# A change to a kernel

A Trainium2 kernel in raw Bass. Each change is traced through the code before it is run; then its result is given, and at the end why.

## The inputs

From the reference program:

~~~python
D_MODEL = 1024
BATCH = 1
SEQ = 512
DEPTH = 1
DEC_BATCH = 8
DEC_SEQ = 1
PAST_LEN = 4096
PAGE_SIZE = 128
NSA_HEADS = 8
NSA_KV_HEADS = 2
NSA_GROUP = NSA_HEADS // NSA_KV_HEADS
NSA_HEAD_DIM = 64
NSA_WIDTH = NSA_HEADS * NSA_HEAD_DIM
NSA_KV_WIDTH = NSA_KV_HEADS * 2 * NSA_HEAD_DIM
ROT_DIM = NSA_HEAD_DIM // 4
ROPE_THETA = 500000.0
CMP_BLOCK = 32
SEL_BLOCK = 64
SEL_RATIO = SEL_BLOCK // CMP_BLOCK
N_SELECT = 16
WINDOW = 512
NSA_QBLOCK = 32
NSA_SCALE = NSA_HEAD_DIM ** -0.5
MLA_HEADS = 8
MLA_Q_LORA = 384
MLA_KV_LORA = 256
MLA_NOPE = 64
MLA_ROPE = 32
MLA_V = 64
MLA_WIDTH = MLA_HEADS * MLA_V
MLA_ROPE_THETA = 10000.0
MLA_QBLOCK = 128
MLA_SCALE = (MLA_NOPE + MLA_ROPE) ** -0.5
RMS_EPS = 1e-6
NEG_INF = -1e30
FORCE_SCORE = 1e4
IN_SPLITS = (NSA_WIDTH, NSA_KV_WIDTH, NSA_KV_WIDTH, NSA_KV_WIDTH, 3 * NSA_HEADS, NSA_WIDTH,
             MLA_Q_LORA, MLA_KV_LORA, MLA_ROPE, MLA_WIDTH, D_MODEL, D_MODEL)
IN_WIDTH = sum(IN_SPLITS)
def setup_inputs(seed: int = 0) -> dict:
    key = jax.random.key(seed)
    ks = jax.random.split(key, 24)
    n_pages = PAST_LEN // PAGE_SIZE
    n_used = DEC_BATCH * n_pages
    n_phys = n_used + max(1, n_used // 4)
    win_len = min(WINDOW, PAST_LEN)
    def nrm(k, shape, scale):
        return scale * jax.random.normal(k, shape, jnp.float32)
    kvrow = (NSA_KV_HEADS, 2, NSA_HEAD_DIM)
    return {
        "x_prompt": nrm(ks[0], (BATCH, SEQ, D_MODEL), 1.0),
        "x_sample": nrm(ks[1], (DEC_BATCH, DEC_SEQ, D_MODEL), 1.0),
        "cache_nsa_cmp": nrm(ks[2], (DEPTH, n_phys, PAGE_SIZE) + kvrow, 1.0),
        "cache_nsa_slc": nrm(ks[3], (DEPTH, n_phys, PAGE_SIZE) + kvrow, 1.0),
        "cache_mla_latent": nrm(ks[4], (DEPTH, n_phys, PAGE_SIZE, MLA_KV_LORA), 1.0),
        "cache_mla_krope": nrm(ks[5], (DEPTH, n_phys, PAGE_SIZE, MLA_ROPE), 1.0),
        "state_nsa_win": nrm(ks[6], (DEPTH, DEC_BATCH, win_len) + kvrow, 1.0),
        "page_table": jax.random.permutation(ks[7], n_phys)[:n_used].reshape(DEC_BATCH, n_pages).astype(jnp.int32),
        "norm_pre": 1.0 + nrm(ks[8], (DEPTH, D_MODEL), 0.05),
        "w_in": nrm(ks[9], (DEPTH, D_MODEL, IN_WIDTH), D_MODEL ** -0.5),
        "pe_cmp": nrm(ks[10], (DEPTH, CMP_BLOCK) + kvrow, 0.1),
        "q_norm": 1.0 + nrm(ks[11], (DEPTH, MLA_Q_LORA), 0.05),
        "w_q_up": nrm(ks[12], (DEPTH, MLA_Q_LORA, MLA_HEADS, MLA_NOPE + MLA_ROPE), MLA_Q_LORA ** -0.5),
        "kv_norm": 1.0 + nrm(ks[13], (DEPTH, MLA_KV_LORA), 0.05),
        "w_kv_up": nrm(ks[14], (DEPTH, MLA_KV_LORA, MLA_HEADS, MLA_NOPE + MLA_V), MLA_KV_LORA ** -0.5),
        "w_proj_a": nrm(ks[15], (DEPTH, NSA_WIDTH, D_MODEL), NSA_WIDTH ** -0.5),
        "w_proj_b": nrm(ks[16], (DEPTH, MLA_WIDTH, D_MODEL), MLA_WIDTH ** -0.5),
        "w_out": nrm(ks[17], (DEPTH, D_MODEL, D_MODEL), D_MODEL ** -0.5),
        "norm_post": 1.0 + nrm(ks[18], (DEPTH, D_MODEL), 0.05),
    }
def setup_inputs(seed=0):
    import zlib
    import numpy as np
    out = dict(_drawn_inputs(seed))
    spreads = {}
    factors = {}
    for name, (base, spread) in spreads.items():
        noise = np.random.default_rng([zlib.crc32(name.encode()), seed]).standard_normal(out[name].shape)
        drawn = base * np.exp(spread * noise) if base else spread * noise
        out[name] = __import__('jax').numpy.asarray(drawn.astype(out[name].dtype))
    for name, factor in factors.items():
        out[name] = (out[name] * factor).astype(out[name].dtype)
    return out
~~~

## The kernel

This version passes the check below. Parts that the changes do not touch are left out, as marked.

~~~python
from contextlib import ExitStack
import numpy as np
import concourse.bass as bass
from concourse import mybir
F32 = mybir.dt.float32
BF16 = mybir.dt.bfloat16
I32 = mybir.dt.int32
U32 = mybir.dt.uint32
ALU = mybir.AluOpType
ACT = mybir.ActivationFunctionType
AX_X = mybir.AxisListType.X
P = 128
D_MODEL = 1024
SEQ = 512
DEC = 8
# ... lines 16 to 28 left out
TILES = SEQ // P
KM = D_MODEL // P
TOK = SEQ + DEC
C_Q, C_KS, C_KW, C_VS, C_VW = 0, 512, 640, 768, 896
C_KC, C_VC, C_GN, C_QD, C_CD, C_KR = 1024, 1152, 1280, 1304, 1688, 1944
W_ATTN = 1976
NG = 4
GW = W_ATTN // NG
JOB = 4096
RING = 3
# ... lines 39 to 135 left out
def build(nc, t):
    ctx = ExitStack()
    with ctx:
        def sb(name, words, dt=F32):
            return ctx.enter_context(nc.sbuf_tensor(name, [P, words], dt))
        class Sems:
            def __init__(self):
                self.made = {}
            def __getitem__(self, name):
                if name not in self.made:
# ... lines 146 to 151 stand in the diff
        ring = sb("ring", RING * JOB)
        W = sb("W", NG * 8 * GW)
        XG = sb("XG", KM * TOK + 24)
        OA = sb("OA", 5 * 512)
        OB = sb("OB", 5 * 512)
        VV = sb("VV", TILES * 256)
        KRR = sb("KRR", RING * 256)
# ... lines 159 to 162 left out
        bank = [ctx.enter_context(nc.psum_tensor(f"bank{i}", [P, 512], F32)) for i in range(8)]
        def C(name, lo=0, width=None, rows=P):
            off, _, w = CST[name]
            return cst[0:rows, off + lo:off + (w if width is None else lo + width)]
# ... lines 167 to 177 left out
        ss5, v5, rs5, rt5 = c_(5), c_(5), c_(5), c_(5)
# ... lines 179 to 188 left out
        od1, oC64, oS64, qmd = c_(64), c_(64), c_(64), c_(64)
# ... lines 190 to 193 left out
        KcT, VcD, mpe, petile = c_(8 * P), c_(8 * P), c_(256), c_(256)
        c_ = Carve(OA, 2560)
        ctmp, PcZ, scD, pcD = c_(256), c_(512), c_(P), c_(P)
# ... lines 197 to 202 stand in the diff
        QZw, Pd, PTd, NMp, RSp = c_(256), c_(512), c_(512), c_(96), c_(96)
        qTraw = qmT[:, 0:2048]
        tmpA, tA, tB, sq2, VcBD = kmT[:, 0:1536], kmT[:, 1536:2048], kmT[:, 2048:2560], kmT[:, 3584:4096], PTd
        rsdiag, ones = kmT[:, 2560:3080], kmT[:, 3080:3208]
        c_ = Carve(XG, 4160)
        qdnT, cT, Sc, pcP, kcBD, vcs, cs32 = c_(3 * TOK), c_(2 * TOK), c_(512), c_(512), c_(64), c_(P), c_(96)
# ... lines 209 to 225 left out
        H = XG[:, 0:4096]
        zsq = Pb[1]
        YD = projD[:, 0:1024]
        N_STORED = 16 * 8
        J_CMP, J_W1, J_W2, J_WIN, J_SLC, J_MLA = 0, 16, 17, 18, 20, 24
# ... lines 231 to 235 left out
        def slot_of(n):
            if n < J_SLC:
                return n % RING
            if n < J_TAIL:
                return (2, 3, 0, 1)[(n - J_SLC) % 4]
# ... lines 241 to 247 stand in the diff
                return 4
            if n < J_TAIL:
                return 8
            return 1 if n in (J_WO0, J_WO1, J_X) else 2
        def slot_sem(n):
            gathered = n < J_W1 or J_SLC <= n < J_MLA
            return f"slot{slot_of(n)}_" + ("gathered" if gathered else "landed")
        landed, total, before, held = {}, {}, {}, {}
        for n in range(N_JOBS):
            total[slot_sem(n)] = total.get(slot_sem(n), 0) + 16 * dmas_of(n)
            landed[n] = total[slot_sem(n)]
            before[n] = held.get(slot_of(n))
            held[slot_of(n)] = n
        def job(n):
            return slot[slot_of(n)]
        def job_landed(eng, n):
            eng.wait_ge(S[slot_sem(n)], landed[n])
# ... lines 265 to 307 left out
        last_tile = {z[1]: v for v, z in enumerate(ztiles)}
        halves = [(z[0], z[2], hf) for z in ztiles for hf in range(2)]
        def evictor(kind):
            return "act" if kind in ("ma", "mb") else "dve"
        def z_evicted(eng, v, hf):
# ... lines 313 to 324 stand in the diff
                eng.wait_ge(S["mv_ps"], m - J_MLA + 1)
            else:
                eng.wait_ge(S["z_ps"], 2 * last_tile[m] + 2)
# ... lines 328 to 342 left out
        def _(sp):
# ... lines 344 to 349 left out
            for k in range(0, KM, 2):
                sp.dma_start(XG[:, k * TOK:(k + 2) * TOK], t["xT"][:, k * TOK:(k + 2) * TOK]).then_inc(S[f"xT_in{k // 2}"], 16)
                for k2 in (k, k + 1):
# ... lines 353 to 359 stand in the diff
            sp.dma_start(qnorm, t["q_norm"]).then_inc(S["vec_in"], 16)
            sp.dma_start(kvn, t["kv_norm"].broadcast_to([P, 256])).then_inc(S["vec_in"], 16)
            slot_free(sp, J_W1)
            sp.dma_start(job(J_W1)[:, 0:3072], t["w_qup"]).then_inc(S[slot_sem(J_W1)], 16)
            sp.dma_start(job(J_W1)[:, 3072:4096], t["w_k"]).then_inc(S[slot_sem(J_W1)], 16)
            slot_free(sp, J_W2)
            sp.dma_start(job(J_W2)[:, 0:1024], t["w_v"]).then_inc(S[slot_sem(J_W2)], 16)
            sp.dma_start(job(J_W2)[0:64, 1024:3072], t["w_kT"]).then_inc(S[slot_sem(J_W2)], 16)
            sp.dma_start(job(J_W2)[:, 3072:3072 + TOK], t["const"][:, NC_CST:NC_CST + TOK]).then_inc(S[slot_sem(J_W2)], 16)
            sp.dma_start(t["o_win"][:, 0:WINDOW - 1, :], t["win"][:, 1:WINDOW, :]).then_inc(S["win_moved"], 16)
            for r in range(2):
                n = J_WIN + r
                slot_free(sp, n)
                for j in range(4):
                    dst = job(n)[:, j * 1024:(j + 1) * 1024].rearrange("p (r c) -> p r c", r=4)
                    sp.dma_start(dst, t["win"][4 * r + j].rearrange("(r p) c -> p r c", p=P)).then_inc(S[slot_sem(n)], 16)
            n_phys = t["latent"].shape[0]
            for n in range(J_MLA, J_TAIL):
                slot_free(sp, n)
                at = 128 + (n - J_MLA) * 8
                with ExitStack() as regs:
                    page_regs = [regs.enter_context(sp.register(f"page{n}_{q}")) for q in range(8)]
                    sp.load(page_regs, pti[0:1, at:at + 8])
                    for q in range(8):
                        page = nc.snap(page_regs[q], engines=[mybir.EngineType.SP], min_val=0, max_val=n_phys - 1)
                        sp.dma_start(job(n)[:, q * 512:(q + 1) * 512], t["latent"][bass.ds(page, 1)].rearrange("a p n -> (a p) n")).then_inc(S[slot_sem(n)], 16)
            def weights(n, src, lo=0, hi=JOB):
                sp.dma_start(job(n)[:, lo:hi], src).then_inc(S[slot_sem(n)], 16)
# ... lines 388 to 397 left out
            sp.dma_start(XG[:, 0:KM * TOK], t["xT"]).then_inc(S["x2_in"], 16)
# ... lines 399 to 411 left out
            sp.dma_start(job(J_X).rearrange("p (t c) -> p t c", t=TILES), t["x"][0:SEQ].rearrange("(t p) c -> p t c", p=P)).then_inc(S["xend_in"], 16)
            sp.wait_ge(S["z_ps"], 2 * tile_no["pa", 7] + 2)
            sp.dma_start(OA[0:DEC, 0:D_MODEL], t["x"][SEQ:TOK]).then_inc(S["xend_in"], 16)
            sp.dma_start(OB[:, 0:D_MODEL], t["norm_post"].broadcast_to([P, D_MODEL])).then_inc(S["xend_in"], 16)
            for tl in range(5):
# ... lines 417 to 419 left out
                else:
                    sp.dma_start(t["o_y"][SEQ:TOK], YD[0:DEC]).then_inc(S["y_out"], 16)
# ... lines 422 to 425 left out
        def _(pool):
            pool.wait_ge(S["pe_zero"], 1)
            pool.dma_start(petile[0:CMP_BLOCK], t["pe"]).then_inc(S["pe_in"], 16)
            def gather(dst, src, col, sem):
                pool.indirect_dma_start(out=dst, out_offset=None, in_=src,
# ... lines 431 to 440 stand in the diff
            pool.dma_start(t["o_win"][:, WINDOW - 1, 0:P], projD[0:DEC, C_KW:C_KW + P]).then_inc(S["stored"], 16)
            pool.dma_start(t["o_win"][:, WINDOW - 1, P:2 * P], projD[0:DEC, C_VW:C_VW + P]).then_inc(S["stored"], 16)
            pool.dma_start(t["o_kr"][0:SEQ].rearrange("(t p) c -> p t c", p=P), pP[:, :, C_KR:W_ATTN]).then_inc(S["stored"], 16)
            pool.dma_start(t["o_kr"][SEQ:TOK], projD[0:DEC, C_KR:W_ATTN]).then_inc(S["stored"], 16)
            pool.wait_ge(S["cn"], 1)
            pool.dma_start(t["o_c"][0:SEQ].rearrange("(t p) c -> p t c", p=P), pP[:, :, C_CD:C_KR]).then_inc(S["stored"], 16)
            pool.dma_start(t["o_c"][SEQ:TOK], projD[0:DEC, C_CD:C_KR]).then_inc(S["stored"], 16)
            pool.wait_ge(S["stored"], N_STORED)
            pool.engine_nop().then_inc(S["kv_stored"], 1)
            pool.wait_ge(S["idxs"], 1)
            for r in range(4):
# ... lines 452 to 455 left out
                for j in range(4):
                    gather(job(n)[:, j * 1024:(j + 1) * 1024], t["slc"], 96 + 4 * r + j, S[slot_sem(n)])
# ... lines 458 to 464 left out
        def group_copied(eng, n):
            eng.wait_ge(S["group_by_act" if n % 2 == 0 else "group_by_dve"], n // 2 + 1)
# ... lines 467 to 493 left out
        def _(pe):
            ident = C("ident")
            pe.wait_ge(S["cst_first"], 16)
            pe.wait_ge(S["ptf"], 3)
            pe.matmul(bank[7][:, 0:32], C("exp8", rows=8), ptf[0:8, 0:32], start=True, stop=True)
            for i2 in range(2):
# ... lines 500 to 508 stand in the diff
                    pe.wait_ge(S["idx"], 2)
                if b >= 1:
                    pe.wait_ge(S["kct"], b)
                pe.transpose(bank[7][:, 0:P], ctmp[:, (b % 2) * P:(b % 2) * P + P], ident).then_inc(S["kct_ps"], 1)
            def project(u):
                half, tl = divmod(u, 4)
                if u >= 2:
                    pe.wait_ge(S["p1_act"], u - 1)
                    pe.wait_ge(S["p1_dve"], u - 1)
                for k in range(KM):
                    if u == 0:
                        pe.wait_ge(S["xg"], k + 1)
                    if u == 0 and k % 2 == 0:
                        pe.wait_ge(S[f"w_in{k // 2}"], 32)
                    if u == 4 and k == 0:
                        pe.wait_ge(S["w_in_rest"], 16 * KM)
                    for n in range(2):
# ... lines 526 to 560 stand in the diff
                if n < 4:
# ... lines 562 to 585 left out
            pe.wait_ge(S["projd"], 1)
            pe.wait_ge(S["cst_in"], 16)
            pe.wait_ge(S["kct"], 8)
# ... lines 589 to 592 left out
            pe.wait_ge(S["vcd"], 8)
# ... lines 594 to 607 stand in the diff
            for n in range(10, 13):
                group(n)
            for n in range(13, 16):
                group(n)
# ... lines 612 to 636 stand in the diff
            group_copied(pe, 15)
            for h in range(8):
                if h == 1:
                    pe.wait_ge(S["vcs"], 1)
# ... lines 641 to 647 left out
                for j in range(3):
                    mm = pe.matmul(bank[qbank[h % 4]][:, :], wq[:, j * 1024 + h * P:j * 1024 + (h + 1) * P],
                                   qdnT[:, j * TOK:j * TOK + SEQ], start=(j == 0), stop=(j == 2))
# ... lines 651 to 653 left out
            for h in range(8):
# ... lines 655 to 661 stand in the diff
            pe.wait_ge(S["qm_dve"], 8)
            for p2 in range(4):
                for ck in range(2):
                    mm = pe.matmul(bank[kbank[p2]][:, :], wk[:, ck * 512 + p2 * P:ck * 512 + (p2 + 1) * P],
                                   cT[:, ck * TOK:ck * TOK + SEQ], start=(ck == 0), stop=(ck == 1))
# ... lines 667 to 677 left out
            pe.wait_ge(S["qmd"], 2)
            pe.wait_ge(S["pcz"], 1)
            for h in range(8):
                for ck in range(2):
                    mm = pe.matmul(bank[6][:, P + ck * 64 + h * 8:P + ck * 64 + h * 8 + 8],
                                   wkT[0:64, h * 256 + ck * P:h * 256 + (ck + 1) * P], qmd[0:64, h * 8:h * 8 + 8],
# ... lines 684 to 702 stand in the diff
                pe.matmul(bank[[2, 3, 0, 4][tl]][:, :], VcBD[:, tl * P:(tl + 1) * P], Sc, start=True, stop=True).then_inc(S["ocp_ps"], 1)
            def values(br, tl, kb, h):
                if br < 2:
                    at = kb * 256 + br * P + (h // 4) * 64
                    return VV[:, at:at + 64]
# ... lines 708 to 868 left out
            def join(what):
# ... lines 870 to 893 left out
                elif what == "coef":
                    pe.wait_ge(S["coef"], 1)
                    pe.transpose(bank[5][:, 320:328], mC[0:8, 0:P], C("ident", 0, 8, rows=8)).then_inc(S["coef_ps"], 1)
# ... lines 897 to 966 left out
        def _(act):
            own = [0]
            def mark(ins):
                own[0] += 1
                ins.then_inc(S["act_own"], 1)
            def settle():
                act.wait_ge(S["act_own"], own[0])
# ... lines 974 to 977 left out
            for tl in range(5):
                rows = P if tl < TILES else DEC
                src = xtok[:, tl * D_MODEL:(tl + 1) * D_MODEL] if tl < TILES else xdec[0:DEC]
# ... lines 981 to 988 left out
            def kct(b):
                act.wait_ge(S["kct_ps"], b + 1)
                copy(KcT[:, b * P:(b + 1) * P], bank[7][:, 0:P]).then_inc(S["kct"], 1)
# ... lines 992 to 1003 stand in the diff
            act.activation(gsig[:, 0:96].rearrange("p (t c) -> p t c", t=TILES), pP[:, :, C_GN:C_QD], ACT.Sigmoid).then_inc(S["gsig"], 1)
            act.wait_ge(S["projd"], 1)
            act.activation(gsig[0:DEC, 96:120], projD[0:DEC, C_GN:C_QD], ACT.Sigmoid).then_inc(S["gsig"], 1)
            for tl in range(5):
                for x, (c, w) in enumerate(((C_QD, Q_LORA), (C_CD, KV_LORA))):
                    rows = P if tl < TILES else DEC
                    src = pP[:, tl, c:c + w] if tl < TILES else projD[0:DEC, c:c + w]
# ... lines 1011 to 1040 left out
            act.activation(pcD[0:64], bank[5][0:64, 0:P], ACT.Exp, bias=nmc[0:64], accum_out=rsc[0:64]).then_inc(S["pce"], 1)
# ... lines 1042 to 1044 left out
            act.wait_ge(S["scs"], 1)
            act.activation(pcP, Sc, ACT.Exp).then_inc(S["pcpe"], 1)
# ... lines 1047 to 1053 stand in the diff
                bk = bank[[2, 3, 0, 1][p2]]
                copy(kmT[0:64, 2 * p2 * 512:(2 * p2 + 1) * 512], bk[0:64, :])
# ... lines 1056 to 1116 left out
            for z in tail:
# ... lines 1118 to 1125 left out
                for hf in range(2):
# ... lines 1127 to 1139 left out
                    elif kind == "wo":
# ... lines 1141 to 1143 left out
                        src = H[:, x * D_MODEL + hf * 512:x * D_MODEL + hf * 512 + 512] if x < TILES else YD[0:DEC, hf * 512:(hf + 1) * 512]
                        act.activation(zsq[0:m, 0:512], src, ACT.Square, accum_out=ssz[0:m, 2 * x + hf:2 * x + hf + 1]).then_inc(S["sqz"], 1)
# ... lines 1146 to 1149 left out
        def _(dve):
            own = [0]
            def mark(ins):
                own[0] += 1
                ins.then_inc(S["dve_own"], 1)
            def settle():
                dve.wait_ge(S["dve_own"], own[0])
            def ts(dst, src, a, op, b=None, op1=None):
                if b is None:
                    return dve.tensor_scalar(dst, src, a, None, op)
                return dve.tensor_scalar(dst, src, a, b, op, op1)
# ... lines 1161 to 1171 left out
            dve.memset(petile, 0.0).then_inc(S["pe_zero"], 1)
# ... lines 1173 to 1179 left out
            dve.wait_ge(S["pt_in"], 64)
            dve.tensor_copy(ptf[0:8, 0:32], pti[0:8, 0:32]).then_inc(S["ptf"], 1)
# ... lines 1182 to 1188 stand in the diff
            for k in range(KM):
# ... lines 1190 to 1196 stand in the diff
            dve.wait_ge(S["mean_sq"], 1)
            dve.wait_ge(S["root"], 1)
            root_inverse(rs5, v5, rt5, tcol[:, 0:5], S["inv_root"], 1)
            dve.wait_ge(S["mpe"], 1)
            def project(u):
                half, tl = divmod(u, 4)
# ... lines 1203 to 1230 stand in the diff
            mark(dve.memset(ones, 1.0))
            for tl in range(TILES):
                mark(ts(rsdiag[:, tl * P:(tl + 1) * P], C("ident"), rs5[:, tl:tl + 1], ALU.mult))
            mark(ts(rsdiag[0:DEC, SEQ:TOK], C("ident", 0, 8, rows=8), rs5[0:DEC, 4:5], ALU.mult))
            settle()
            dve.engine_nop().then_inc(S["rsdiag"], 1)
# ... lines 1237 to 1239 left out
            for h in range(8):
                e, g, k = h % 2, h // 4, h // 2
                dst = QZraw[64 * g:64 * g + 64, h:h + 7 * 72 + 1:72]
                ts(dst, bank[7][64 * e:64 * e + 64, P + 8 * k:P + 8 * k + 8], NSA_SCALE, ALU.mult).then_inc(S["qzraw"], 1)
            def group(n):
# ... lines 1245 to 1256 left out
                elif n == 13:
                    ins = dve.tensor_copy(cT[:, 0:SEQ], bk[:, :])
                else:
                    ins = dve.tensor_copy(kmT[64:96, 0:SEQ], bk[0:32, :])
# ... lines 1261 to 1273 stand in the diff
            def rotate(x, half, heads, cos, sin, rows, tiles):
                n = tiles * heads * half
                def v4(ap):
                    return ap[0:rows, 0:n].rearrange("p (t h c) -> p t h c", t=tiles, h=heads)
# ... lines 1278 to 1301 left out
            ts(v2[:, :, 1], ss2[:, :, 1], 1.0 / KV_LORA, ALU.mult, EPS, ALU.add).then_inc(S["mean_sq"], 1)
# ... lines 1303 to 1314 left out
            for tl in range(5):
                rows = P if tl < TILES else DEC
# ... lines 1317 to 1323 left out
            ts(pcD[0:64], pcD[0:64], rcc[0:64], ALU.mult).then_inc(S["pcd"], 1)
# ... lines 1325 to 1334 left out
            for g in range(2):
                for e in range(2):
                    dst = QZw.rearrange("p (b c) -> p b c", b=8)[64 * g:64 * g + 64, :, 4 * g + e:4 * g + e + 3:2]
                    src = bank[7][64 * e:64 * e + 64, P + 8 * (4 + 2 * g):P + 8 * (6 + 2 * g)].rearrange("p (k b) -> p b k", k=2)
# ... lines 1339 to 1341 left out
            for j in range(3):
                mark(ts(qdnT[:, j * TOK + SEQ:(j + 1) * TOK], dcol(10 + j), qnorm[:, j:j + 1], ALU.mult))
            mark(dve.tensor_copy(cTn[:, 0:8], dcol(13)))
            mark(dve.tensor_copy(cTn[:, 8:16], dcol(14)))
# ... lines 1346 to 1366 stand in the diff
                return ap.unsqueeze(2).broadcast_to([P, 32, 16])
# ... lines 1368 to 1382 left out
            dve.wait_ge(S["gsig"], 2)
# ... lines 1384 to 1390 stand in the diff
                if b < 7:
# ... lines 1392 to 1416 left out
            dve.tensor_reduce(R16[0:16], onehot, AX_X, ALU.add).then_inc(S["r16"], 1)
            job_landed(dve, J_W2)
            ropeT = job(J_W2)[:, 3072:3072 + TOK]
            for h in range(8):
                dve.wait_ge(S["qm_ps"], h + 1)
                bk = bank[[3, 0, 1, 4][h % 4]]
                mark(dve.scalar_tensor_tensor(tA[64:96], bk[64:96, :], MLA_SCALE, ropeT[64:96, 0:SEQ], ALU.mult, ALU.mult))
                mark(dve.scalar_tensor_tensor(tB[64:96], bk[96:128, :], MLA_SCALE, ropeT[96:128, 0:SEQ], ALU.mult, ALU.mult))
# ... lines 1425 to 1431 stand in the diff
                return ap.rearrange("p (h b) -> p h b", h=8)
            mark(dve.scalar_tensor_tensor(hb(tA[64:96, 0:64]), hb(bank[6][64:96, 64:128]), MLA_SCALE, rt8(slice(64, 96)), ALU.mult, ALU.mult))
            mark(dve.scalar_tensor_tensor(hb(tB[64:96, 0:64]), hb(bank[6][96:128, 64:128]), MLA_SCALE, rt8(slice(96, 128)), ALU.mult, ALU.mult))
            settle()
# ... lines 1436 to 1453 stand in the diff
                dve.wait_ge(S["ocp_ps"], tl + 1)
                mark(dve.tensor_copy(OA[:, tl * TOK:tl * TOK + SEQ], bank[[2, 3, 0, 4][tl]][:, :]))
# ... lines 1456 to 1466 left out
            for s2 in range(2):
                for g in range(2):
                    for e in range(2):
                        dst = QZs[64 * s2:64 * s2 + 64].rearrange("p (b g s c) -> p b g s c", b=8, g=2, s=2)[:, :, g, s2, e:e + 3:2]
                        src = bank[7][64 * e:64 * e + 64, P + 8 * (4 + 2 * g):P + 8 * (6 + 2 * g)].rearrange("p (k b) -> p b k", k=2)
                        mark(ts(dst, src, NSA_SCALE, ALU.mult))
            dve.wait_ge(S["qmd"], 2)
# ... lines 1474 to 1491 left out
            def scale_p(u):
# ... lines 1493 to 1497 left out
                if br < 2:
                    g = tl * 24 + h * 3 + 1 + br
                    ts(p, p, CFp[:, u:u + 1], ALU.mult, gsig[:, g:g + 1], ALU.mult).then_inc(S["p_scaled"], 1)
                else:
                    ts(p, p, CFp[:, u:u + 1], ALU.mult).then_inc(S["p_scaled"], 1)
            def read_out(p):
# ... lines 1504 to 1511 left out
                else:
                    dve.tensor_tensor(OA[:, at:at + P], bank[3][:, 0:P], OA[:, at:at + P], ALU.add).then_inc(S["o"], 1)
# ... lines 1514 to 1615 left out
            def join(what):
# ... lines 1617 to 1645 left out
                    mark(dve.tensor_tensor(coefN[0:8].rearrange("p (b h) -> p b h", b=8), C("ident", 0, 8, rows=8).unsqueeze(2).broadcast_to([8, 8, 8]),
                                           spread(mC[0:8, P:136], 8), ALU.mult))
# ... lines 1648 to 1658 left out
                elif what == "gate":
# ... lines 1660 to 1663 left out
                    dve.tensor_tensor(decode(OA), decode(OA), bank[4][:, 0:32].rearrange("p (k c) -> p k c", k=4), ALU.mult).then_inc(S["gated"], 1)
# ... lines 1665 to 1667 left out
            for z in tail:
# ... lines 1669 to 1674 left out
                for hf in range(2):
# ... lines 1676 to 1701 left out
                    else:
                        dve.wait_ge(S["z_ps"], 2 * v + hf + 1)
                        if x < TILES:
                            at = x * D_MODEL + hf * 512
                            ts(H[:, at:at + 512], bk[:, :], 0.5, ALU.mult).then_inc(S["z_by_dve"], 1)
# ... lines 1707 to 1799 left out
~~~

## The check

Each version is built for the chip and then run in the instruction-level simulator with its race detector on. The run must end, and the outputs must be finite and agree with the reference within bounds. A version can fail by a data race, a semaphore race, a deadlock, NaN or inf, wrong values, a read of memory that it has not written, or a refusal by the build. The simulator fills memory that was never written with NaN and refuses most reads of bytes that still belong to an earlier tile.

## Change 1, to the kernel above

~~~diff
--- before.py
+++ after.py
@@ -146,6 +146,7 @@
                     self.made[name] = ctx.enter_context(nc.semaphore(name))
                 return self.made[name]
         S = Sems()
+        PREP_PS = {name: at + 1 for at, name in enumerate(("idx", "mpe", "scd", "gbh", "rsb", "pcd", "kcp", "vcp", "vrep", "scp", "qmd", "r16T", "idxs", "pcpT", "ocd"))}
         cst = sb("cst", NC_CST)
         projP = sb("projP", TILES * W_ATTN)
         projD = sb("projD", W_ATTN)
@@ -197,6 +198,8 @@
         impD, imp2, m16, f16, R16, RT16, rowb, ptf = c_(64), c_(64), c_(16), c_(16), c_(16), c_(16), c_(64), c_(128)
         bh24, nmc, rsc, rcc, kvn = c_(24), c_(1), c_(1), c_(1), c_(256)
         QZraw = OA[:, 2048:2560]
+        sum4, sum2 = VV[:, 0:1024], KRR[:, 0:512]
+        sum1 = [KRR[:, 512:768], OA[:, 1692:1948]]
         i16 = sb("i16", 16, U32)
         c_ = Carve(W, 15808)
         qrT, KT2, qmT, kmT, vm = c_(2048), c_(2048), c_(4096), c_(4096), c_(2048)
@@ -241,7 +244,7 @@
             return TAIL_SLOT[n]
         def dmas_of(n):
             if n < J_W1:
-                return 2
+                return 0
             if n < J_WIN:
                 return 2 + n - J_W1
             if n < J_MLA:
@@ -313,12 +316,17 @@
             if v >= 0:
                 e = evictor(ztiles[v][0])
                 eng.wait_ge(S["z_by_" + e], sum(1 for x in halves[:2 * v + hf + 1] if evictor(x[0]) == e))
+        N_GATHERS, N_HALVES = 32, 2 * RING
+        def half_slot(g):
+            return ring[:, (g % N_HALVES) * 2048:(g % N_HALVES + 1) * 2048]
         def slot_free(eng, n):
             m = before[n]
             if m is None:
                 return
-            if m < J_WIN:
-                eng.wait_ge(S["jobs_used"], m + 1 if m < J_W1 else J_WIN)
+            if m < J_W1:
+                eng.wait_ge(S["summed"], max(g for g in range(N_GATHERS) if g % N_HALVES // 2 == slot_of(m)) + 1)
+            elif m < J_WIN:
+                eng.wait_ge(S["jobs_used"], 2)
             elif m < J_MLA:
                 eng.wait_ge(S["do_ps"], max(c["q"] for c in chunks if c["job"] == m) + 1)
             elif m < J_TAIL:
@@ -353,7 +361,7 @@
                     sp.dma_start(W[:, k2 * W_ATTN:k2 * W_ATTN + 2 * GW], t["w_attn"][:, k2, 0:2 * GW]).then_inc(S[f"w_in{k // 2}"], 16)
             sp.dma_start(xtok.rearrange("p (t c) -> p t c", t=TILES), t["x"][0:SEQ].rearrange("(t p) c -> p t c", p=P)).then_inc(S["xtok_in"], 16)
             sp.dma_start(xdec[0:DEC], t["x"][SEQ:TOK]).then_inc(S["xtok_in"], 16)
-            sp.wait_ge(S["jobs_used"], 2)
+            sp.wait_ge(S["summed"], 4)
             for k in range(KM):
                 sp.dma_start(W[:, k * W_ATTN + 2 * GW:(k + 1) * W_ATTN], t["w_attn"][:, k, 2 * GW:]).then_inc(S["w_in_rest"], 16)
             sp.dma_start(cst[:, NC_FIRST:NC_CST], t["const"][:, NC_FIRST:NC_CST]).then_inc(S["cst_in"], 16)
@@ -431,10 +439,10 @@
                                         in_offset=bass.IndirectOffsetOnAxis(ap=idxi[:, col:col + 1], axis=0)).then_inc(sem, 16)
             pool.wait_ge(S["idx"], 2)
             pool.wait_ge(S["w_in3"], 32)
-            for n in range(J_W1):
-                slot_free(pool, n)
-                for i in range(2):
-                    gather(job(n)[:, i * 2048:(i + 1) * 2048], t["cmp"], 2 * n + i, S[slot_sem(n)])
+            for g in range(N_GATHERS):
+                if g >= N_HALVES:
+                    pool.wait_ge(S["summed"], g - N_HALVES + 1)
+                gather(half_slot(g), t["cmp"], g, S[f"half{g % N_HALVES}"])
             pool.wait_ge(S["rot"], 4)
             pool.dma_start(t["o_kv"][0:SEQ].rearrange("(t p) c -> p t c", p=P), pP[:, :, C_KS:C_GN]).then_inc(S["stored"], 16)
             pool.dma_start(t["o_kv"][SEQ:TOK], projD[0:DEC, C_KS:C_GN]).then_inc(S["stored"], 16)
@@ -500,9 +508,9 @@
                 for jl in range(2):
                     mm = pe.matmul(bank[7][64 * i2:64 * i2 + 64, 32:96].rearrange("p (a h l) -> p l a h", h=2, l=2)[:, jl], C("exp4", 64 * jl, 64, rows=4),
                                    ptf[0:4, 32:96].rearrange("p (a i h) -> p i a h", i=2, h=2)[:, i2], start=True, stop=True)
-            mm.then_inc(S["idx_ps"], 1)
+            mm.then_inc(S["prep_ps"], 1)
             pe.wait_ge(S["pe_in"], 16)
-            pe.matmul(bank[6][:, 0:256], C("onesmean"), petile, start=True, stop=True).then_inc(S["mpe_ps"], 1)
+            pe.matmul(bank[6][:, 0:256], C("onesmean"), petile, start=True, stop=True).then_inc(S["prep_ps"], 1)
             def key_transpose(b):
                 pe.wait_ge(S["ctmp"], b + 1)
                 if b == 0:
@@ -526,35 +534,32 @@
                         w = k * W_ATTN + (2 * half + n) * GW
                         mm = pe.matmul(bank[2 * (u % 2) + n][:, 0:GW], XG[:, k * TOK + tl * P:k * TOK + (tl + 1) * P],
                                        W[:, w:w + GW], start=(k == 0), stop=(k == KM - 1))
-                mm.then_inc(S["p1"], 1)
-            def average(b):
-                job_landed(pe, 2 * b)
-                job_landed(pe, 2 * b + 1)
-                if b == 1:
-                    pe.wait_ge(S["mpe"], 1)
-                if b >= 2:
-                    pe.wait_ge(S["vcd"], b - 1)
-                for r in range(8):
-                    for i in range(4):
-                        src = job(2 * b + i // 2)[:, (i % 2) * 2048 + r * 256:(i % 2) * 2048 + (r + 1) * 256]
-                        mm = pe.matmul(bank[5 + b % 2][32 * i:32 * i + 32, 0:256], C("pool"), src,
-                                       start=(r == 0), stop=(r == 7))
-                mm.then_inc(S["jobs_used"], 2)
-            project(0)
-            project(1)
-            for b in range(8):
-                if b >= 1:
+                    if k == KM - 1:
+                        mm.then_inc(S["p1"], 1)
+                    if u >= 2 and k in POOL_AFTER:
+                        average(5 * (u - 2) + POOL_AFTER.index(k))
+            POOL_AFTER = (0, 2, 4, 5, 7)
+            def average(g):
+                b, i = divmod(g, 4)
+                pe.wait_ge(S["sum1"], g + 1)
+                if i == 0:
+                    if b == 1:
+                        pe.wait_ge(S["mpe"], 1)
+                    if b >= 2:
+                        pe.wait_ge(S["vcd"], b - 1)
+                pe.matmul(bank[5 + b % 2][32 * i:32 * i + 32, 0:256], C("pool"), sum1[g % 2], start=True, stop=True).then_inc(S["pooled"], 1)
+                if i == 3 and b >= 1:
                     key_transpose(b - 1)
-                average(b)
-                if b + 2 < 8:
-                    project(b + 2)
-                if b == 6:
-                    for k in range(KM):
-                        for n in range(NG):
-                            w = k * W_ATTN + n * GW
-                            mm = pe.matmul(bank[4][32 * n:32 * n + DEC, 0:GW], XG[:, k * TOK + SEQ:(k + 1) * TOK], W[:, w:w + GW],
-                                           start=(k == 0), stop=(k == KM - 1))
-                    mm.then_inc(S["p1d"], 1)
+            for u in range(8):
+                project(u)
+            for k in range(KM):
+                for n in range(NG):
+                    w = k * W_ATTN + n * GW
+                    mm = pe.matmul(bank[4][32 * n:32 * n + DEC, 0:GW], XG[:, k * TOK + SEQ:(k + 1) * TOK], W[:, w:w + GW],
+                                   start=(k == 0), stop=(k == KM - 1))
+            mm.then_inc(S["p1d"], 1)
+            for g in range(5 * 6, N_GATHERS):
+                average(g)
             key_transpose(7)
             def group(n):
                 c, w = GROUPS[n]
@@ -594,14 +599,14 @@
             for b in range(8):
                 mm = pe.matmul(bank[5][0:64, 0:P], QZraw[:, b * 64:(b + 1) * 64], KcT[:, b * P:(b + 1) * P],
                                start=(b == 0), stop=(b == 7))
-            mm.then_inc(S["scd_ps"], 1)
+            mm.then_inc(S["prep_ps"], 1)
             pe.wait_ge(S["gsig"], 2)
             pe.matmul(bank[6][0:64, 0:24], C("b2bh", rows=8), gsig[0:DEC, 96:120], start=True, stop=True)
             pe.wait_ge(S["rsdiag"], 1)
-            pe.matmul(bank[6][:, 24:32], ones[0:DEC], rsdiag[0:DEC, SEQ:TOK], start=True, stop=True).then_inc(S["gbh_ps"], 1)
+            pe.matmul(bank[6][:, 24:32], ones[0:DEC], rsdiag[0:DEC, SEQ:TOK], start=True, stop=True).then_inc(S["prep_ps"], 1)
             pe.wait_ge(S["p1d_out"], 1)
             pe.wait_ge(S["rsdiag"], 1)
-            pe.matmul(bank[4][:, :], ones, rsdiag[:, 0:SEQ], start=True, stop=True).then_inc(S["rsb_ps"], 1)
+            pe.matmul(bank[4][:, :], ones, rsdiag[:, 0:SEQ], start=True, stop=True).then_inc(S["prep_ps"], 1)
             for n in range(4, 10):
                 group(n)
             group_dec(range(4, 10))
@@ -612,25 +617,25 @@
             group_dec(range(10, 16))
             pe.wait_ge(S["pcd"], 1)
             pe.matmul(bank[5][0:16, P:2 * P], C("headsum", rows=64), pcD[0:64, :], start=True, stop=True)
-            pe.transpose(bank[5][:, 256:320], pcD[0:64, :], C("ident", 0, 64, rows=64)).then_inc(S["pcd_ps"], 1)
+            pe.transpose(bank[5][:, 256:320], pcD[0:64, :], C("ident", 0, 64, rows=64)).then_inc(S["prep_ps"], 1)
             pe.wait_ge(S["rsb"], 1)
             for tl in range(TILES):
                 pe.matmul(bank[4][:, 0:16], pP[:, tl, C_KC:C_KC + P], C("poolp", tl * 16, 16), start=(tl == 0), stop=False)
-            pe.matmul(bank[4][:, 0:16], petile[:, 0:P], C("onesmean", 0, 16), start=False, stop=True).then_inc(S["kcp_ps"], 1)
+            pe.matmul(bank[4][:, 0:16], petile[:, 0:P], C("onesmean", 0, 16), start=False, stop=True).then_inc(S["prep_ps"], 1)
             group_copied(pe, 12)
             for tl in range(TILES):
                 pe.matmul(bank[0][0:16, 0:P], C("poolp", tl * 16, 16), pP[:, tl, C_VC:C_VC + P], start=(tl == 0), stop=False)
-            pe.matmul(bank[0][0:16, 0:P], C("onesmean", 0, 16), petile[:, P:256], start=False, stop=True).then_inc(S["vcp_ps"], 1)
+            pe.matmul(bank[0][0:16, 0:P], C("onesmean", 0, 16), petile[:, P:256], start=False, stop=True).then_inc(S["prep_ps"], 1)
             pe.wait_ge(S["vcs"], 1)
             group_copied(pe, 13)
-            pe.matmul(bank[1][:, 0:P], C("rep16", rows=16), vcs[0:16, :], start=True, stop=True).then_inc(S["vrep_ps"], 1)
+            pe.matmul(bank[1][:, 0:P], C("rep16", rows=16), vcs[0:16, :], start=True, stop=True).then_inc(S["prep_ps"], 1)
             pe.wait_ge(S["kcbd"], 1)
             group_copied(pe, 14)
             for tl in range(TILES):
                 for k in range(4):
                     mm = pe.matmul(bank[2][:, tl * P + k * 32:tl * P + (k + 1) * 32], qTraw[:, k * 512 + tl * P:k * 512 + (tl + 1) * P],
                                    kcBD[:, (k // 2) * 32:(k // 2 + 1) * 32], start=True, stop=True)
-            mm.then_inc(S["scp_ps"], 1)
+            mm.then_inc(S["prep_ps"], 1)
             job_landed(pe, J_W1)
             wq, wk = job(J_W1)[:, 0:3072], job(J_W1)[:, 3072:4096]
             qbank = [3, 0, 1, 4]
@@ -655,7 +660,7 @@
                 for j in range(3):
                     mm = pe.matmul(bank[6][:, 64 + 8 * h:72 + 8 * h], wq[:, j * 1024 + h * P:j * 1024 + (h + 1) * P],
                                    qdnT[:, j * TOK + SEQ:(j + 1) * TOK], start=(j == 0), stop=(j == 2))
-            mm.then_inc(S["qmd_ps"], 1)
+            mm.then_inc(S["prep_ps"], 1)
             kbank = [2, 3, 0, 1]
             pe.wait_ge(S["sc_read"], 1)
             pe.wait_ge(S["qm_act"], 8)
@@ -684,19 +689,19 @@
                                    start=True, stop=True)
             mm.then_inc(S["jobs_used"], 2)
             pe.wait_ge(S["r16"], 1)
-            pe.transpose(bank[5][0:16, 0:16], R16[0:16, :], C("ident", 0, 16, rows=16)).then_inc(S["r16T_ps"], 1)
+            pe.transpose(bank[5][0:16, 0:16], R16[0:16, :], C("ident", 0, 16, rows=16)).then_inc(S["prep_ps"], 1)
             pe.wait_ge(S["rt16"], 1)
-            pe.matmul(bank[5][:, 16:32], C("exp16", rows=16), RT16[0:16, :], start=True, stop=True).then_inc(S["idxs_ps"], 1)
+            pe.matmul(bank[5][:, 16:32], C("exp16", rows=16), RT16[0:16, :], start=True, stop=True).then_inc(S["prep_ps"], 1)
             pe.wait_ge(S["pcp"], 1)
             pe.wait_ge(S["km"], 4)
             for tl in range(TILES):
                 mm = pe.transpose(bank[1][:, tl * P:(tl + 1) * P], pcP[:, tl * P:(tl + 1) * P], ident)
-            mm.then_inc(S["pcpT_ps"], 1)
+            mm.then_inc(S["prep_ps"], 1)
             pe.wait_ge(S["idxs"], 1)
             for b in range(8):
                 mm = pe.matmul(bank[5][0:64, 384:512], PcZ[:, b * 64:(b + 1) * 64], VcD[:, b * P:(b + 1) * P],
                                start=(b == 0), stop=(b == 7))
-            mm.then_inc(S["ocd_ps"], 1)
+            mm.then_inc(S["prep_ps"], 1)
             pe.wait_ge(S["vm"], 4)
             pe.wait_ge(S["pcpT"], 1)
             for tl in range(TILES):
@@ -992,12 +997,13 @@
             act.wait_ge(S["inv_root"], 1)
             for u in range(8):
                 half, tl = divmod(u, 4)
+                for b in range(8):
+                    if 2 + (4 * b + 7) // 5 == u:
+                        kct(b)
                 act.wait_ge(S["p1"], u + 1)
                 at = tl * W_ATTN + 2 * half * GW
-                if u >= 3:
-                    kct(u - 3)
                 act.activation(projP[:, at:at + GW], bank[2 * (u % 2)][:, 0:GW], ACT.Copy, scale=rs5[:, tl:tl + 1]).then_inc(S["p1_act"], 1)
-            for b in (5, 6, 7):
+            for b in (6, 7):
                 kct(b)
             act.wait_ge(S["p1_act"], 8)
             act.wait_ge(S["p1_dve"], 8)
@@ -1047,7 +1053,7 @@
             for h in range(8):
                 act.wait_ge(S["qm_ps"], h + 1)
                 copy(qmT[0:64, h * 512:(h + 1) * 512], bank[[3, 0, 1, 4][h % 4]][0:64, :], MLA_SCALE).then_inc(S["qm_act"], 1)
-            act.wait_ge(S["qmd_ps"], 1)
+            act.wait_ge(S["prep_ps"], PREP_PS["qmd"])
             copy(qmd[0:64], bank[6][0:64, 64:128], MLA_SCALE).then_inc(S["qmd"], 1)
             for p2 in range(4):
                 act.wait_ge(S["km_ps"], p2 + 1)
@@ -1182,7 +1188,7 @@
             dve.tensor_copy(ptf[0:4, 32:96], pti[0:4, 32:96]).then_inc(S["ptf"], 1)
             dve.tensor_copy(ptf[0:16, 96:128], pti[0:16, 96:128]).then_inc(S["ptf"], 1)
             dve.wait_ge(S["cst_first"], 16)
-            dve.wait_ge(S["idx_ps"], 1)
+            dve.wait_ge(S["prep_ps"], PREP_PS["idx"])
             ts(idxi[:, 0:32], bank[7][:, 0:32], 16.0, ALU.mult, C("mod", 0, 1), ALU.add).then_inc(S["idx"], 1)
             ts(idxi[:, 32:96], bank[7][:, 32:96], 32.0, ALU.mult, C("mod", 1, 1), ALU.add).then_inc(S["idx"], 1)
             dve.wait_ge(S["norm_in"], 16)
@@ -1190,7 +1196,7 @@
                 if k % 2 == 0:
                     dve.wait_ge(S[f"xT_in{k // 2}"], 16)
                 ts(XG[:, k * TOK:(k + 1) * TOK], XG[:, k * TOK:(k + 1) * TOK], normpre[:, k:k + 1], ALU.mult).then_inc(S["xg"], 1)
-            dve.wait_ge(S["mpe_ps"], 1)
+            dve.wait_ge(S["prep_ps"], PREP_PS["mpe"])
             dve.tensor_copy(mpe, bank[6][:, 0:256]).then_inc(S["mpe"], 1)
             dve.wait_ge(S["ss"], 1)
             ts(v5, ss5, 1.0 / D_MODEL, ALU.mult, EPS, ALU.add).then_inc(S["mean_sq"], 1)
@@ -1203,28 +1209,45 @@
                 dve.wait_ge(S["p1"], u + 1)
                 at = tl * W_ATTN + (2 * half + 1) * GW
                 ts(projP[:, at:at + GW], bank[2 * (u % 2) + 1][:, 0:GW], rs5[:, tl:tl + 1], ALU.mult).then_inc(S["p1_dve"], 1)
-            project(0)
-            project(1)
-            for b in range(8):
-                dve.wait_ge(S["jobs_used"], 2 * (b + 1))
+            def gather_sum(g):
+                dve.wait_ge(S[f"half{g % N_HALVES}"], 16 * (g // N_HALVES + 1))
+                x = half_slot(g)
+                dve.tensor_tensor(sum4, x[:, 0:1024], x[:, 1024:2048], ALU.add).then_inc(S["summed"], 1)
+                dve.wait_ge(S["summed"], g + 1)
+                mark(dve.tensor_tensor(sum2, sum4[:, 0:512], sum4[:, 512:1024], ALU.add))
+                settle()
+                if g >= 2:
+                    dve.wait_ge(S["pooled"], g - 1)
+                dve.tensor_tensor(sum1[g % 2], sum2[:, 0:256], sum2[:, 256:512], ALU.add).then_inc(S["sum1"], 1)
+                if g % 4 == 1 and g >= 4:
+                    block_keys(g // 4 - 1)
+            def block_keys(b):
+                dve.wait_ge(S["pooled"], 4 * (b + 1))
                 if b >= 2:
                     dve.wait_ge(S["kct_ps"], b - 1)
                 bk = bank[5 + b % 2]
                 dve.tensor_tensor(ctmp[:, (b % 2) * P:(b % 2 + 1) * P], bk[:, 0:P], mpe[:, 0:P], ALU.add).then_inc(S["ctmp"], 1)
                 dve.tensor_tensor(VcD[:, b * P:(b + 1) * P], bk[:, P:256], mpe[:, P:256], ALU.add).then_inc(S["vcd"], 1)
-                if b + 2 < 8:
-                    project(b + 2)
-                if b == 6:
-                    dve.wait_ge(S["p1d"], 1)
-                    for n in range(NG):
-                        ins = dve.tensor_copy(projD[0:DEC, n * GW:(n + 1) * GW], bank[4][32 * n:32 * n + DEC, 0:GW])
-                        if n < NG - 1:
-                            mark(ins)
-                        else:
-                            ins.then_inc(S["p1d_out"], 1)
-                    settle()
-                    dve.wait_ge(S["p1d_out"], 1)
-                    ts(projD[0:DEC, :], projD[0:DEC, :], rs5[0:DEC, 4:5], ALU.mult).then_inc(S["projd"], 1)
+            project(0)
+            for u in range(1, 8):
+                for g in range(5 * (u - 1), 5 * (u - 1) + 3 if u < 7 else 5 * (u - 1)):
+                    gather_sum(g)
+                project(u)
+                for g in range(5 * (u - 1) + 3, 5 * u if u < 7 else 5 * (u - 1)):
+                    gather_sum(g)
+            for g in range(5 * 6, N_GATHERS):
+                gather_sum(g)
+            dve.wait_ge(S["p1d"], 1)
+            for n in range(NG):
+                ins = dve.tensor_copy(projD[0:DEC, n * GW:(n + 1) * GW], bank[4][32 * n:32 * n + DEC, 0:GW])
+                if n < NG - 1:
+                    mark(ins)
+                else:
+                    ins.then_inc(S["p1d_out"], 1)
+            settle()
+            dve.wait_ge(S["p1d_out"], 1)
+            ts(projD[0:DEC, :], projD[0:DEC, :], rs5[0:DEC, 4:5], ALU.mult).then_inc(S["projd"], 1)
+            block_keys(7)
             dve.wait_ge(S["cst_in"], 16)
             mark(dve.memset(maskb[:, 0:384], 0.0))
             mark(dve.tensor_copy(maskb[:, 384:512], C("causal")))
@@ -1261,13 +1284,13 @@
                 ins.then_inc(S["group_by_dve"], 1)
             group(1)
             group(3)
-            dve.wait_ge(S["scd_ps"], 1)
+            dve.wait_ge(S["prep_ps"], PREP_PS["scd"])
             dve.tensor_reduce(nmc[0:64], bank[5][0:64, 0:P], AX_X, ALU.max, negate=True).then_inc(S["nmc"], 1)
-            dve.wait_ge(S["gbh_ps"], 1)
+            dve.wait_ge(S["prep_ps"], PREP_PS["gbh"])
             mark(dve.tensor_tensor(bh24[0:64], bank[6][0:64, 0:24], C("own3", rows=64), ALU.mult))
             settle()
             dve.tensor_reduce(g3[0:64], bh24[0:64].rearrange("p (h c) -> p c h", h=8), AX_X, ALU.add).then_inc(S["g3"], 1)
-            dve.wait_ge(S["rsb_ps"], 1)
+            dve.wait_ge(S["prep_ps"], PREP_PS["rsb"])
             mark(dve.tensor_copy(RSB[0], bank[4][:, 0:256]))
             mark(dve.tensor_copy(RSB[1][:, 256:264], bank[6][:, 24:32]))
             dve.tensor_copy(RSB[1][:, 0:256], bank[4][:, 256:512]).then_inc(S["rsb"], 1)
@@ -1346,21 +1369,21 @@
             dve.tensor_copy(krn[0:32], dcol(15, slice(0, 32))).then_inc(S["tdec_rest"], 1)
             mark(dve.memset(kcBD, 0.0))
             settle()
-            dve.wait_ge(S["kcp_ps"], 1)
+            dve.wait_ge(S["prep_ps"], PREP_PS["kcp"])
             for g in range(2):
                 for e in range(2):
                     ins = dve.tensor_copy(kcBD[64 * e:64 * e + 64, g * 32 + e * 16:g * 32 + e * 16 + 16], bank[4][64 * g:64 * g + 64, 0:16])
                     if g + e < 2:
                         mark(ins)
             ins.then_inc(S["kcbd"], 1)
-            dve.wait_ge(S["vcp_ps"], 1)
+            dve.wait_ge(S["prep_ps"], PREP_PS["vcp"])
             dve.tensor_copy(vcs[0:16], bank[0][0:16, 0:P]).then_inc(S["vcs"], 1)
-            dve.wait_ge(S["vrep_ps"], 1)
+            dve.wait_ge(S["prep_ps"], PREP_PS["vrep"])
             dve.tensor_tensor(VcBD.rearrange("p (g h c) -> p g h c", g=2, h=4),
                               bank[1][:, 0:P].rearrange("p (g c) -> p g c", g=2).unsqueeze(2).broadcast_to([P, 2, 4, 64]),
                               C("headsel16").rearrange("p (g h) -> p g h", g=2).unsqueeze(3).broadcast_to([P, 2, 4, 64]),
                               ALU.mult).then_inc(S["vcbd"], 1)
-            dve.wait_ge(S["scp_ps"], 1)
+            dve.wait_ge(S["prep_ps"], PREP_PS["scp"])
             def by_block(ap, lo=0):
                 return ap.rearrange("p (t n) -> p t n", t=TILES).unsqueeze(2).broadcast_to([P, TILES, 8, 16])
             def by_head(ap):
@@ -1384,7 +1407,7 @@
             mark(dve.tensor_tensor(cs32[:, 32:64], cs32[:, 64:96], gsig[:, 0:96].rearrange("p (x c) -> p x c", c=3)[:, :, 0], ALU.mult))
             settle()
             dve.tensor_tensor(p3, p3, by_head(cs32[:, 32:64]), ALU.mult).then_inc(S["pcp"], 1)
-            dve.wait_ge(S["pcd_ps"], 1)
+            dve.wait_ge(S["prep_ps"], PREP_PS["pcd"])
             mark(dve.tensor_reduce(impD[0:16], bank[5][0:16, P:2 * P].rearrange("p (n c) -> p n c", c=2), AX_X, ALU.add))
             for b in range(8):
                 ins = dve.tensor_copy(PcZ[:, b * 72:b * 72 + 8], bank[5][:, 256 + 8 * b:264 + 8 * b])
@@ -1425,7 +1448,7 @@
                 settle()
                 dve.tensor_tensor(qmT[64:96, h * 512:(h + 1) * 512], tA[64:96], tB[64:96], ALU.add).then_inc(S["qm_dve"], 1)
                 dve.wait_ge(S["qm_dve"], h + 1)
-            dve.wait_ge(S["qmd_ps"], 1)
+            dve.wait_ge(S["prep_ps"], PREP_PS["qmd"])
             def rt8(rows):
                 return ropeT[rows, SEQ:TOK].unsqueeze(1).broadcast_to([32, 8, 8])
             def hb(ap):
@@ -1436,18 +1459,18 @@
             dve.tensor_tensor(qmd[64:96], tA[64:96, 0:64], tB[64:96, 0:64], ALU.add).then_inc(S["qmd"], 1)
             dve.wait_ge(S["qmd"], 2)
             mark(dve.tensor_copy(kmT[64:96, 512:4096].rearrange("p (h c) -> p h c", h=7), kmT[64:96, 0:512].unsqueeze(1).broadcast_to([32, 7, 512])))
-            dve.wait_ge(S["jobs_used"], J_WIN)
-            dve.wait_ge(S["r16T_ps"], 1)
+            dve.wait_ge(S["jobs_used"], 2)
+            dve.wait_ge(S["prep_ps"], PREP_PS["r16T"])
             dve.tensor_copy(RT16[0:16], bank[5][0:16, 0:16]).then_inc(S["rt16"], 1)
-            dve.wait_ge(S["idxs_ps"], 1)
+            dve.wait_ge(S["prep_ps"], PREP_PS["idxs"])
             ts(idxi[:, 96:112], bank[5][:, 16:32], C("mod", 2, 1), ALU.add).then_inc(S["idxs"], 1)
-            dve.wait_ge(S["ocd_ps"], 1)
+            dve.wait_ge(S["prep_ps"], PREP_PS["ocd"])
             mark(ts(oC64[0:64], bank[5][0:64, 384:448], C("ggrp", 0, 1, rows=64), ALU.mult))
             settle()
             mark(dve.scalar_tensor_tensor(oC64[0:64], bank[5][0:64, 448:512], C("ggrp", 1, 1, rows=64), oC64[0:64], ALU.mult, ALU.add))
             settle()
             mark(ts(oC64[0:64], oC64[0:64], g3[0:64, 0:1], ALU.mult))
-            dve.wait_ge(S["pcpT_ps"], 1)
+            dve.wait_ge(S["prep_ps"], PREP_PS["pcpT"])
             dve.tensor_copy(Sc, bank[1][:, :]).then_inc(S["pcpT"], 1)
             settle()
             for tl in range(TILES):
~~~

### Trace

1. Hunks in order.
   - `PREP_PS` maps 15 names to 1..15 for one semaphore `prep_ps`.
   - `sum4` (VV 0:1024), `sum2` (KRR 0:512), `sum1` (KRR 512:768 and OA 1692:1948).
   - `dmas_of(n < J_W1)` becomes 0.
   - `half_slot` is new; `slot_free` uses `summed` for m < 16 and `jobs_used` 2 for m = 16, 17.
   - SP waits `summed` 4 before the rest of W.
   - Pool issues 32 gathers into six halves on `half0..5`.
   - PE: `average(g)` is one matmul over `sum1[g % 2]` with `pooled`, woven into `project(u)`; p1d moves after `project(7)`; 15 `_ps` increments become `prep_ps`.
   - ACT: `kct` is placed by formula; one wait becomes `prep_ps`.
   - DVE: `gather_sum`, `block_keys`, a new loop, and renamed waits.

2. `prep_ps` numbering. PE increments in program order: idx 1, mpe 2, scd 3, gbh 4, rsb 5, pcd 6, kcp 7, vcp 8, vrep 9, scp 10, qmd 11, r16T 12, idxs 13, pcpT 14, ocd 15. The tuple has the same order. The Trainium skill (TensorE page) states that matmuls complete in program order, so a count names its producer. DVE waits pcd (6) after scp (10) and pcpT (14) after ocd (15); both are already met. Only PE increments it, each by 1. No wait gained a producer that comes later on PE than before.

3. Space of the sums. The OA carve: ctmp, PcZ, scD and pcD end at 1024; impD and imp2 1152; m16, f16, R16, RT16 1216; rowb 1280; ptf 1408; bh24 1432; nmc, rsc, rcc 1435; kvn 1691. OA 1692:1948 lies between kvn and `QZraw` at 2048. VV has 4 x 256 = 1024 words and KRR 768, so all three fit. Some aliases are in left-out lines. KRR reads or writes for MLA belong to the later phase, and the printed VV use is `values`. ACT's work after projection first waits `projd`, which DVE raises after `gather_sum(31)`.

4. Values. Formerly eight matmuls added the chunks r*256 of one 2048-word half. Now 1024+1024, 512+512, 256+256 sum the same eight chunks column by column, and `C("pool")` is applied once. Gather g was job g//2, half g%2; the old block b, index i read job 2b+i//2, half i%2, which is g = 4b+i. `divmod(g, 4)` restores b and i, and the output quadrant is 32*i. Every gathered word is fp32 from a landed DMA. The result agrees up to rounding.

5. Half slots. ring has 12288 words = 6 x 2048. Gather 6 waits `summed` 1; gather 31 (half 1) waits 26, meaning g=25 was read. DVE waits `half` at 16*(g//6+1): g=31 needs 96, and half 1 receives g = 1, 7, 13, 19, 25, 31, six DMAs = 96. Half 5 gets g = 5..29, five, and g=29 waits 80. Each next gather on a half follows DVE's read of the previous one, so no two gathers in flight share a semaphore.

6. Slots handed on. J_W1=16 is in slot 1 after job 13: halves 2, 3, largest g 27, wait 28. J_W2 is in slot 2 after job 14: g 29, wait 30. J_WIN=18 is in slot 0 after job 15: g 31, wait 32. J_WIN+1 and slot 2's next use wait `jobs_used` 2, whose only printed increment is the one after the wkT matmuls; all earlier PE reads of W1 and W2 are done by then. Zeroed `dmas_of` makes `slotN_gathered` start at 0 for J_SLC, which matches the cmp gathers leaving those semaphores. DVE's own wait also became 2.

7. DVE hazards in `gather_sum`. sum4 to sum2: wait `summed` g+1. sum2 to sum1: `settle()`. Does the next sum2 write overtake the previous sum1 read? Between them stands the wait `summed` g+2 on a later DVE instruction; the VectorE queue is strict FIFO, and that add sits behind the sum1 add, so its completion follows. The next sum4 write follows the settled sum2 add. For sum1[g%2], `pooled` >= g-1 means average g-2 has read it. PE reads it after `sum1` >= g+1.

8. First trips for deadlock. DVE: project(0), g0, g1, g2. g2 needs `pooled` 1, from average(0) in PE project(2) at k=0; that project needs `p1_dve` 1, given. Then DVE project(1), g3 (pooled 2), g4 (3), g5 (4), block_keys(0) (pooled 4), g6 (5), g7. g7 needs pooled 6, from average(5) in project(3), which needs `p1_dve` 2: given. SP's `summed` 4 needs averages 0 and 1 only, in project(2) on the first half of W, so `w_in_rest` for u=4 is not circular.

9. Middle and last trips. Before DVE project(u), g up to 5(u-1)+2 needs average 5(u-1), in PE project(u+1), whose wait is p1_dve u, i.e. DVE project(u-1), done. u=6: g27 needs average(25) in project(7), needing p1_dve 6, given. PE then needs g28 for average(28), produced after DVE project(6), which needs p1 7: given. g29 needs pooled 28 (average 27). DVE project(7) needs p1 8, raised before average(29). g30 and g31 need pooled 29 and 30; average(29) only needs g29. PE issues p1d before averages 30 and 31, so DVE's p1d wait is met.

10. Key blocks. block_keys(b) runs at g = 4b+5, before average(4b+7) asks `ctmp` b+1 and before average(4b+8) asks `vcd` b+1. For b=6, g=29 waits pooled 28 and kct_ps 5; average(27) raises pooled before key_transpose(5). key_transpose(6) in average(31) needs ctmp 7, from g29. block_keys(7) waits pooled 32 and kct_ps 6. key_transpose(7) needs ctmp 8, and nothing DVE awaits before block_keys(7) lies behind it.

11. ACT. 2+(4b+7)//5 for b=0..7: 3, 4, 5, 5, 6, 7, 8, 9, so b=6, 7 go to the tail. Transpose b stands in average(4b+7), inside that same project(u). PE's project(u) needs p1_act u-1; ACT has already issued u of them. In project(5), key_transpose(3) needs kct 3; ACT does kct(2), then kct(3), before it waits p1. No cycle.

12. PSUM. The averages and transposes interrupt open groups in banks 0..3 but write banks 5, 6 and 7. Per the Trainium skill on PSUM, `first_mm` clears only its bank and the quadrants written, so the open sums survive, and the four i quadrants are independent. Bank 5+b%2 is rewritten after `vcd` b-1, following DVE's last read of block b-2; bank 6 for b=1 waits `mpe`. Bank 7 is guarded by `idx` 2 and `kct` b. p1d's bank 4 is read after `p1d` and rewritten after `p1d_out`.

13. Operand legality: the DVE adds are fp32 SBUF to SBUF starting at partition 0 in both inputs; the matmul is K=128, M=32, N=256 into a quadrant. `POOL_AFTER` and `average` are bound before `project(0)` is called.

14. Weighing. No fault was found. The riskiest new access is the PE read of `sum1[g % 2]` against DVE's rewrite, closed by `dve.wait_ge(S["pooled"], g - 1)`. The residual risk is an alias of VV, KRR or a `jobs_used` wait in left-out lines. The forecast is a pass.

Verdict before the run: it passes the check (chance of passing: 88 in 100).

### Result

The version passed the check. It also gave the right result on a Trainium2 chip.

## Why change 1 passed

A near version deadlocked:

~~~text
DeadlockException: Deadlock detected!
simulate(): machine quiescent with 26 timeline(s) still parked — deadlock:
  Core 0: PE waits for ACT, ACT waits for PE.
  Core 0: PE is stuck at I-2616 (Matmult, kernel.py:520): kct (Sem165) is 3 and must be >= 4. ACT I-6330 (Activation, kernel.py:980) would add 1, but comes 1 instruction after I-6329, where ACT is stuck; 4 more instructions would add to it.
  Core 0: ACT is stuck at I-6329 (EventSemaphore, just before kernel.py:980): p1 (Sem156) is 6 and must be >= 7. PE I-2620 (Matmult, kernel.py:535) would add 1, but comes 4 instructions after I-2616, where PE is 
~~~

From that version to this one:

~~~diff
--- before.py
+++ after.py
@@ -998,10 +998,11 @@
             for u in range(8):
                 half, tl = divmod(u, 4)
+                for b in range(8):
+                    if 2 + (4 * b + 7) // 5 == u:
+                        kct(b)
                 act.wait_ge(S["p1"], u + 1)
                 at = tl * W_ATTN + 2 * half * GW
-                if u >= 3:
-                    kct(u - 3)
                 act.activation(projP[:, at:at + GW], bank[2 * (u % 2)][:, 0:GW], ACT.Copy, scale=rs5[:, tl:tl + 1]).then_inc(S["p1_act"], 1)
-            for b in (5, 6, 7):
+            for b in (6, 7):
                 kct(b)
             act.wait_ge(S["p1_act"], 8)
~~~

The place most likely to break is the loop between PE and ACT over `kct`. `key_transpose(b)` runs inside `average(4b+7)` and waits `kct` >= b. `p1` is raised only at `k == KM - 1`.

In `project(6)`, `average(23)` stands at k=5, ahead of that increment, and `key_transpose(4)` needs `kct` 4, which `kct(3)` gives.

The near version issued `kct(u - 3)` after `act.wait_ge(S["p1"], u + 1)`. At u=6 ACT had done `kct(0)` to `kct(2)` and waited `p1` >= 7, with `kct(3)` one instruction behind. The message shows exactly this: `kct` is 3 and must be >= 4, and `p1` is 6 and must be >= 7. At u=5 that order still worked, because `average(19)` follows the `p1` increment at k=7.

This version places `kct(b)` by `if 2 + (4 * b + 7) // 5 == u` before the `p1` wait. ACT issues `kct(2)` and `kct(3)` at u=5 and `kct(4)` at u=6. So `kct(3)` depends only on `key_transpose(3)`, at the end of `project(5)`, and PE's wait in `project(6)` can be met.

The deciding rule is that an in-order queue must not put a producer behind a wait that its own consumer satisfies only after its wait on that producer. It comes from the code and the message.

The trace in hindsight. The forecast was right. Step 11 decided it: its slots 3, 4, 5, 5, 6, 7, 8, 9 recount correctly, though it tried only `project(5)`, not `project(6)`, where the near version stuck.

Step 8 is false in "needs averages 0 and 1 only": `summed` 4 comes from the first add of g=3, ahead of that trip's `pooled` wait, so only `average(0)` is needed.

Step 3 is false in "first waits `projd`": the first `gsig` activation waits `p1_act` 8 and `p1_dve` 8, and precedes the `projd` wait.

Step 3 also rested on left-out aliases of VV and KRR, and step 7 inferred completion order from a FIFO queue. The pass settles both doubts for the simulator; the chip run showed a right result only.

To carry over. When work is woven into a producer's loop before its completion increment, check for each woven wait that the other engine issues the answering instruction ahead of its own wait on that increment, on every trip and not just one.
